# A change to a kernel

A Trainium2 kernel in Tile. Each change is traced through the code before it is run; then its result is given, and at the end why.

## The inputs

From the reference program:

~~~python
D_MODEL = 1024
BATCH = 1
SEQ = 256
DEPTH = 2
N_A_LAYERS = DEPTH // 2
N_B_LAYERS = DEPTH - N_A_LAYERS
N_DENSE_FFN = (DEPTH + 1) // 2
N_MOE_FFN = DEPTH // 2
D_RNN = D_MODEL
RNN_BLOCKS = 8
RNN_BLOCK_W = D_RNN // RNN_BLOCKS
CONV_W = 4
LRU_C = 8.0
MEM_TOKENS = 256
MEM_HEADS = 4
MEM_HEAD_DIM = D_MODEL // 8
MEM_W = MEM_HEADS * MEM_HEAD_DIM
DIFF_HEADS = 8
DIFF_HEAD_DIM = D_MODEL // 16
DIFF_V_DIM = 2 * DIFF_HEAD_DIM
DIFF_QK_W = DIFF_HEADS * 2 * DIFF_HEAD_DIM
DIFF_V_W = DIFF_HEADS * DIFF_V_DIM
Q_BLOCK = 128
FFN_DIM = (7 * D_MODEL) // 2
N_EXPERTS = 8
TOP_K = 2
EXPERT_DIM = FFN_DIM
MOE_BLOCK = 256
LN_EPS = 1e-5
DEEPNORM_ALPHA = (2.0 * DEPTH) ** 0.25
DEEPNORM_BETA = (8.0 * DEPTH) ** -0.25
kernel_name = "yoco_rglru_diffattn_moe_deepnorm"
~~~

The reference program's inputs, by name, type and shape:

~~~text
x: float32 [1, 256, 1024]
mem: float32 [1, 256, 1024]
a_w_in: float32 [1, 1024, 2560]
a_conv_w: float32 [1, 4, 1024]
a_conv_b: float32 [1, 1024]
a_w_rgate: float32 [1, 8, 128, 128]
a_b_rgate: float32 [1, 1024]
a_w_igate: float32 [1, 8, 128, 128]
a_b_igate: float32 [1, 1024]
a_lambda: float32 [1, 1024]
a_w_out: float32 [1, 1536, 1024]
w_kv_shared: float32 [1024, 2048]
b_w_q: float32 [1, 1024, 1536]
b_lambda: float32 [1, 4, 64]
b_subln_g: float32 [1, 128]
b_w_out: float32 [1, 1536, 1024]
mem_w_kv: float32 [2, 1024, 1024]
ffn_w13: float32 [1, 1024, 7168]
ffn_w2: float32 [1, 3584, 1024]
moe_router: float32 [1, 1024, 8]
moe_w13: float32 [1, 8, 1024, 7168]
moe_w2: float32 [1, 8, 3584, 1024]
ln_g: float32 [2, 2, 1024]
ln_b: float32 [2, 2, 1024]
~~~

## The kernel

This version passes the check below. Parts that the changes do not touch are left out, as marked.

~~~python
import math
from collections import deque
from contextlib import ExitStack
import concourse.bass as bass
import concourse.tile as tile
from concourse import mybir
from concourse.bass import ds
from concourse._compat import with_exitstack
F32 = mybir.dt.float32
F32R = mybir.dt.float32r
BF16 = mybir.dt.bfloat16
I32 = mybir.dt.int32
AF = mybir.ActivationFunctionType
OP = mybir.AluOpType
AX = mybir.AxisListType
ET = mybir.EngineType
T = 256
D = 1024
KT = D // 128
FFN = 3584
NE = 8
ALPHA = 4.0 ** 0.25
EPS = 1e-5
LAM_INIT = 0.8 - 0.6 * math.exp(-0.3)
BIG = 1.0e6
NJ = FFN // 512
N_RAW = 4
N_PARTS = 5
N_EARLY = 4
class Stream:
    def __init__(self, nc, free, room):
        self.nc, self.free, self.room = nc, deque(free), deque(room)
        self.todo, self.loaded, self.ready, self.hold = deque(), deque(), deque(), False
        self.known, self.half, self.pair = False, None, None
    def add(self, ap, a, b, cols=False, whole=False):
        self.todo.append((ap, a, b, cols, whole))
    def add_plain(self, dst, src):
        self.todo.append((src, dst, None, None, None))
    def load(self):
        while self.todo and (self.todo[0][2] is None or self.free):
            if callable(self.todo[0][0]) and not self.known:
                return
            ap, a, b, cols, whole = self.todo.popleft()
            if b is None:
                self.nc.sync.dma_start(a, ap)
                continue
            slot = self.free.popleft()
            pool, name, again = slot
            v = pool.tile([128, 2048], F32, name=name)[:, :a * b].rearrange("p (a b) -> p a b", a=a)
            self.nc.sync.dma_start(v, ap() if callable(ap) else ap)
            self.loaded.append(([v] if whole else self.halves(v, cols), cols, whole, slot))
    @staticmethod
    def halves(v, cols):
        a, b = v.shape[1:]
        if a == 1:
            return [v]
        return [v[:, :, h * b // 2:(h + 1) * b // 2] if cols else v[:, h * a // 2:(h + 1) * a // 2] for h in range(2)]
    def back(self, place):
        pool, name, again = place
        if again is self.room or again is True and type(name) is tuple:
            self.room.append((pool, name if type(name) is tuple else (name,), True))
        elif again:
            self.free.append(place)
    def uses(self, slots):
        return any(slot in slots for slot in list(self.free) + [l[3] for l in self.loaded] +
                   ([self.half[3]] if self.half else []))
    def tiles(self, place, n, m, parts):
        pool, names, _ = place
        if len(names) == 2:
            return [pool.tile([128, n, m], F32R, name=name) for name in names]
        t = pool.tile([128, 2048], F32R, name=names[0])[:, :parts * n * m]
        return t.rearrange("p (s a b) -> s p a b", s=parts, a=n)
    def split(self):
        nc = self.nc
        self.load()
        while self.room and not self.hold and (self.loaded or self.half):
            place = self.room.popleft()
            if self.half:
                hi, src, cols, slot, first, whole = self.half
                self.half = None
                lo = self.tiles(place, *src.shape[1:], 1)[0]
                nc.vector.tensor_sub(lo, src, hi.bitcast(F32))
                self.back(slot)
                pieces = list(zip(self.halves(hi, cols), self.halves(lo, cols)))
                pieces = [(*w, (first, place) if w is pieces[-1] else ()) for w in pieces]
                if whole == "pair" and not self.pair:
                    self.pair = pieces
                else:
                    if self.pair:
                        pieces = [w for two in zip(self.pair, pieces) for w in two]
                        self.pair = None
                    self.ready += pieces
            else:
                todo, cols, whole, slot = self.loaded[0]
                src = todo.pop(0)
                if not todo:
                    self.loaded.popleft()
                if whole:
                    hi = self.tiles(place, *src.shape[1:], 1)[0]
                    nc.scalar.activation(hi, src, AF.Copy)
                    self.half = hi, src, cols, slot, place, whole
                else:
                    if not todo:
                        self.back(slot)
                    hi, lo = self.tiles(place, *src.shape[1:], 2)
                    nc.scalar.activation(hi, src, AF.Copy)
                    nc.vector.tensor_sub(lo, src, hi.bitcast(F32))
                    self.ready.append((hi, lo, (place,)))
            self.load()
    def take(self, n):
        self.split()
        got = [self.ready.popleft() for _ in range(n)]
        for _, _, places in got:
            for place in places:
                self.back(place)
        return [g[:2] for g in got]
    def get(self):
        return self.take(1)[0]
@with_exitstack
def trunk(ctx, tc, x, mem, a_w_in, a_conv_w, a_conv_b, a_w_rgate, a_b_rgate, a_w_igate, a_b_igate,
# ... lines 121 to 123 left out
    PE, ACT, DVE, POOL, SP = nc.tensor, nc.scalar, nc.vector, nc.gpsimd, nc.sync
    const = ctx.enter_context(tc.tile_pool(name="const", bufs=1))
    rawp = ctx.enter_context(tc.tile_pool(name="raw", bufs=1))
    parts = ctx.enter_context(tc.tile_pool(name="parts", bufs=1))
    res = ctx.enter_context(tc.tile_pool(name="res", bufs=1))
    xr = ctx.enter_context(tc.tile_pool(name="xr", bufs=1))
    small = ctx.enter_context(tc.tile_pool(name="small", bufs=2))
    psum = ctx.enter_context(tc.tile_pool(name="psum", bufs=4, space=bass.MemoryType.PSUM))
    ctx.enter_context(tc.manual_schedule())
    def bank():
        return psum.tile([128, 512], F32, name="mm")
    turn_ = [0]
    def banks(which=None):
        turn_[0] ^= 1
        a = psum.tile([128, 1024], F32, name=f"acc{turn_[0] if which is None else which}", bufs=1)
        return [a[:, :512], a[:, 512:]]
    side, in_turn = deque(), [1]
    def tick(n=1):
        for _ in range(n):
            while side:
                g = side.popleft()
                try:
                    next(g)
                    side.append(g) if in_turn else side.appendleft(g)
                    break
                except StopIteration:
                    pass
    def drain(g=None):
        if g is None:
            while side:
                tick()
        else:
            for _ in g:
                pass
    def wslice(w, r0, nk, c0, nco):
        return w[r0:r0 + nk * 128, c0:c0 + nco].rearrange("(k p) f -> p k f", p=128)
    PLACE = {0: [(0, 0, 64)], 1: [(1, 0, 128), (1, 128, 8)], 5: [(5, 0, 64)], 6: [(6, 0, 64)], 7: [(7, 0, 64)]}
    for p in range(2, 5):
        PLACE[p] = [(p, 0, 128)]
    ids = {}
    def stages(p):
        for j in range(NJ + 1):
            if j < NJ:
                yield (p, "g", j)
                yield (p, "u", j)
            if j:
                yield (p, "w", j - 1)
    def chain(*places):
        out_ = []
        for p in places:
            s_ = list(stages(p))
            out_ = out_[:-1] + s_[:2] + out_[-1:] + s_[2:] if out_ else s_
        return out_
    def merge(a, b):
        out_, i = [], 0
        for n, x_ in enumerate(a):
            out_.append(x_)
            k = (n + 1) * len(b) // len(a)
            out_ += b[i:k]
            i = k
        return out_
    def join(a, b):
        return a[:-1] + b[:2] + a[-1:] + b[2:]
# ... lines 187 to 192 left out
    def expert_id(p):
        if p not in ids:
            ids[p] = nc.values_load(
                ord_i[0:1, p - 1:p], engines=[ET.SP], min_val=0, max_val=NE - 1,
                skip_runtime_bounds_check_because="one of the numbers 1 to 7, taken by a permutation")
        return ids[p]
    def stage_loads(seq, moving=()):
        def rows_(w, p, r0, nk, c0, n):
            if p == 0:
                return wslice(w[0, 0], r0, nk, c0, n)
            return lambda: w[0, ds(expert_id(p), 1), r0:r0 + nk * 128, c0:c0 + n].rearrange(
                "o (k p) f -> p (o k) f", p=128)
# ... lines 205 to 214 left out
    gl = res.tile([128, KT, T], F32, name="h0")
    x_t = res.tile([128, 2, D], F32, name="h1")
    for t in range(2):
        SP.dma_start(x_t[:, t], x[0, t * 128:(t + 1) * 128, :])
    def stream():
        return Stream(nc, [(rawp, f"raw{i}", True) for i in range(N_RAW)],
                      [(parts, (f"part{i}",), True) for i in range(N_PARTS)])
    st = stream()
    def add_w(w, c0, n):
        for i in range(n):
            st.add(wslice(w, 0, KT, c0 + i * 256, 256), 8, 256, True)
    def add_t(w, c0):
        for k in range(2):
            st.add(wslice(w, k * 512, 4, c0, 512), 4, 512)
    def add_rows(w, r0, n):
        for i in range(n):
            st.add(wslice(w, r0 + i * 256, 2, 0, D), 2, D)
# ... lines 232 to 234 left out
    st.late = len(st.todo)
# ... lines 236 to 259 left out
    jp = const.tile([128, 128], I32, name="jp")
    POOL.iota(jp, pattern=[[1, 128]], base=0, channel_multiplier=-1)
    rt = const.tile([128, KT, NE], F32, name="rt")
    POOL.dma_start(rt, moe_router[0].rearrange("(k p) e -> p k e", p=128))
    ident = const.tile([128, 128], F32, name="ident")
    DVE.tensor_scalar(ident, jp, 0.0, None, op0=OP.is_equal)
    before = const.tile([128, 128], BF16, name="before")
    DVE.tensor_scalar(before, jp, 0.0, None, op0=OP.is_gt)
    ones = const.tile([128, 128], BF16, name="ones")
    DVE.memset(ones, 1.0)
    slots = const.tile([128, 320], F32, name="slots")
    POOL.iota(slots, pattern=[[1, 320]], base=0, channel_multiplier=0, allow_small_or_imprecise_dtypes=True)
    b_rt = const.tile([128, NE], F32, name="b_rt")
    halves = const.tile([128, 8], F32, name="halves")
    DVE.memset(halves, -0.5)
    def keep_warm(n):
        p = bank().rearrange("p (a b) -> p a b", a=4)
        for _ in range(n):
            PE.matmul(p, lhsT=ones, rhs=ones[:, None].to_broadcast([128, 4, 128]), start=True, stop=True)
    def transpose_split(src, hi, lo, t):
        for h in range(2):
            p = bank().rearrange("p (k c) -> p k c", k=4)
            for k in range(4):
                PE.transpose(p[:, k], src[:, (4 * h + k) * 128:(4 * h + k + 1) * 128], ident)
            c = slice(t * 128, (t + 1) * 128)
            ACT.activation(hi[:, 4 * h:4 * h + 4, c], p, AF.Copy)
            DVE.tensor_sub(lo[:, 4 * h:4 * h + 4, c], p, hi[:, 4 * h:4 * h + 4, c].bitcast(F32))
    def feature_major(src, ts):
        for t in ts:
            if t is not None:
                transpose_split(src[:, t], x_hi, x_lo, t)
                st.hold = t == 0
            yield
    def mm3(o, l_hi, l_lo, r_hi, r_lo, start, stop):
        PE.matmul(o, lhsT=l_hi, rhs=r_hi, start=start, stop=False)
        PE.matmul(o, lhsT=l_hi, rhs=r_lo, start=False, stop=False)
        PE.matmul(o, lhsT=l_lo, rhs=r_hi, start=False, stop=stop)
    def w_piece(a_hi, a_lo):
        p = bank().rearrange("p (m c) -> p m c", m=2)
        for m in range(2):
            w_hi, w_lo = st.get()
            for k in range(KT):
                mm3(p[:, m], w_hi[:, k], w_lo[:, k], a_hi[:, k], a_lo[:, k], k == 0, k == KT - 1)
            if m == 0:
                tick()
        return p
    def t_pieces(a_hi, a_lo, per=1):
        p = [bank() for _ in range(2)]
        for h in range(4):
            w_hi, w_lo = st.get()
            for t in range(2):
                c = slice(t * 128, (t + 1) * 128)
                for k in range(2):
                    mm3(p[t], a_hi[:, 2 * h + k, c], a_lo[:, 2 * h + k, c], w_hi[:, k], w_lo[:, k],
                        h == 0 and k == 0, h == 3 and k == 1)
            if h < 3:
                tick(per)
        return p
    def rows_part(acc, w, l_hi, l_lo, kt, toks, first, last):
        w_hi, w_lo = w
        for t in toks:
            c = slice(t * 128, (t + 1) * 128)
            for h in range(2):
                f = slice(h * 512, (h + 1) * 512)
                mm3(acc[t][h], l_hi[:, kt, c], l_lo[:, kt, c], w_hi[:, 0, f], w_lo[:, 0, f], first, last)
    def load_gb(gb, layer, i):
        for s, v in enumerate((ln_g, ln_b)):
            row = v[layer, i:i + 1, :]
            POOL.dma_start(gb[:, s], row.to_broadcast([128, D]) if hasattr(row, "to_broadcast") else row)
        return gb
    def ln_head(r, gb):
        stats = small.tile([128, 2, 6], F32, name="stats")
        for h in range(2):
            DVE.bn_stats(stats[:, h], r[:, h * 512:(h + 1) * 512])
        mv = small.tile([128, 2], F32, name="mv")
        DVE.bn_aggr(mv, stats)
        var = small.tile([128, 1], F32, name="var")
        DVE.tensor_scalar(var, mv[:, 1:2], EPS, None, op0=OP.add)
        rstd = small.tile([128, 1], F32, name="rstd", bufs=3)
# ... lines 339 to 343 left out
    def ln_tail(r, rstd, gb, dst):
        for h in range(2):
            f = slice(h * 512, (h + 1) * 512)
            DVE.scalar_tensor_tensor(dst[:, f], r[:, f], rstd, gb[:, 1, f], op0=OP.mult, op1=OP.add)
    def ln_rows(r, gb, dst):
        ln_tail(r, ln_head(r, gb), gb, dst)
    def residual(r, acc_t, h_t):
        for h in range(2):
            f = slice(h * 512, (h + 1) * 512)
            DVE.scalar_tensor_tensor(r[:, f], h_t[:, f], ALPHA, acc_t[h], op0=OP.mult, op1=OP.add)
        return r
    pa = ExitStack()
    act = pa.enter_context(tc.tile_pool(name="act", bufs=1))
    x_hi = xr.tile([128, KT, T], F32R, name="x_hi")
    x_lo = xr.tile([128, KT, T], F32R, name="x_lo")
    vec = act.tile([128, 73], F32, name="vec")
    k1 = act.tile([128, 4, T], F32, name="k1")
    v1 = act.tile([128, 2, 512], F32, name="v1")
    def mem_attention(at, nb, turned, q, k, v, go, kept):
        p, sm = {}, {}
        pts = [a.rearrange("p (h m t) -> p h m t", h=2, m=2) for a in turned]
        mx, pair = {}, {}
        def scores(h0):
            pair[h0] = banks()
            mx[h0] = at.tile([128, 2, 2], F32, name="mx")
            for i in range(2):
                s = pair[h0][i].rearrange("p (t m) -> p t m", t=2)
                for t in range(2):
                    PE.matmul(s[:, t], lhsT=q[:, h0 + i, t * 128:(t + 1) * 128], rhs=k[:, h0 + i],
                              start=True, stop=True)
            for i in range(2):
                DVE.tensor_reduce(mx[h0][:, i], pair[h0][i].rearrange("p (t m) -> p t m", t=2), axis=AX.X, op=OP.max)
            DVE.tensor_scalar(mx[h0], mx[h0], -(128.0 ** -0.5), None, op0=OP.mult)
        def expo(h0):
            p[h0] = at.tile([128, D], F32, name="mem_t", bufs=nb).rearrange("p (i t m) -> p i t m", i=2, t=2)
            sm[h0] = at.tile([128, 2, 2], F32, name="sm")
            for i in range(2):
                for t in range(2):
                    ACT.activation(p[h0][:, i, t], pair[h0][i][:, t * T:(t + 1) * T], AF.Exp,
                                   bias=mx[h0][:, i, t:t + 1], scale=128.0 ** -0.5,
                                   accum_out=sm[h0][:, i, t:t + 1])
        def normalize(h0):
            DVE.reciprocal(sm[h0], sm[h0])
            for i in range(2):
                for t in range(2):
                    DVE.tensor_scalar(p[h0][:, i, t], p[h0][:, i, t], sm[h0][:, i, t:t + 1], None, op0=OP.mult)
        def turn(h0):
            pair[h0] = [bank(), bank()]
            for i in range(2):
                pt = pair[h0][i].rearrange("p (m t) -> p m t", m=2)
                for t in range(2):
                    for m in range(2):
                        PE.transpose(pt[:, m, t * 128:(t + 1) * 128], p[h0][:, i, t, m * 128:(m + 1) * 128], ident)
        def keep(h0):
            for i in range(2):
                ACT.activation(pts[h0 // 2][:, i], pair[h0][i].rearrange("p (m t) -> p m t", m=2), AF.Copy)
        def apply(h0):
            o = bank().rearrange("p (i t) -> p i t", i=2)
            for i in range(2):
                h = h0 + i
                for m in range(2):
                    PE.matmul(o[:, i], lhsT=v[:, m, h * 128:(h + 1) * 128], rhs=pts[h0 // 2][:, i, m],
                              start=m == 0, stop=m == 1)
            c = slice(8 + h0, 10 + h0)
            ACT.activation(cat_hi[:, c], o, AF.Copy)
            DVE.tensor_sub(cat_lo[:, c], o, cat_hi[:, c].bitcast(F32))
# ... lines 410 to 434 left out
    mp = memp.enter_context(tc.tile_pool(name="memp", bufs=1))
    mem_hi = mp.tile([128, KT, T], F32R, name="mem_hi")
    mem_lo = mp.tile([128, KT, T], F32R, name="mem_lo")
    catp = ExitStack()
    cp = catp.enter_context(tc.tile_pool(name="cat", bufs=1))
    cat_hi = cp.tile([128, 12, T], F32R, name="cat_hi")
    cat_lo = cp.tile([128, 12, T], F32R, name="cat_lo")
    l0 = ExitStack()
    lp = l0.enter_context(tc.tile_pool(name="l0", bufs=1))
    lt = l0.enter_context(tc.tile_pool(name="l0t", bufs=2))
    rows = lp.tile([73, 128], F32, name="rows")
# ... lines 446 to 453 left out
    w_ri = lp.tile([128, 2, 8, 128], F32, name="w_ri")
    mem_t = [lt.tile([128, D], F32, name="mem_t") for _ in range(2)]
# ... lines 456 to 471 left out
    sp8 = lp.tile([128, 8], F32, name="sp8")
    nsp8 = lp.tile([128, 8], F32, name="nsp8")
    q0 = lp.tile([128, 4, T], F32, name="q0")
    def vectors():
        p = bank()
        PE.transpose(p[:, :73], rows, ident[:73, :73])
        DVE.tensor_copy(vec, p[:, :73])
    def softplus():
        lam = vec[:, 56:64]
        m, e, d, s, s2, q = (lp.tile([128, 8], F32, name=f"sp{i}") for i in range(6))
        DVE.tensor_scalar(e, lam, -1.0, None, op0=OP.mult)
        DVE.tensor_scalar(m, e, 0.0, None, op0=OP.max)
        DVE.tensor_tensor(e, e, lam, op=OP.min)
        ACT.activation(e, e, AF.Exp)
        yield
        DVE.tensor_scalar(d, e, 2.0, None, op0=OP.add)
# ... lines 488 to 497 left out
        DVE.scalar_tensor_tensor(q, q, 1.0, s, op0=OP.add, op1=OP.mult)
        DVE.scalar_tensor_tensor(q, q, 2.0, m, op0=OP.mult, op1=OP.add)
        DVE.tensor_scalar(sp8, q, 8.0, None, op0=OP.mult)
# ... lines 501 to 503 left out
    def rnn_half(n0, zp):
        u = lp.tile([128, 4, T], F32, name="u")
        ga = lp.tile([128, 4, T], F32, name="ga")
        gi = lp.tile([128, 4, T], F32, name="gi")
        th = zp[:, :, 0:T]
        def conv(k):
            f = n0 + k
            DVE.tensor_scalar(u[:, k], zp[:, k, 0:T], vec[:, f:f + 1], vec[:, 32 + f:33 + f],
                              op0=OP.mult, op1=OP.add)
            for j in range(1, 4):
                DVE.scalar_tensor_tensor(u[:, k], zp[:, k, j:j + T], vec[:, 8 * j + f:8 * j + f + 1], u[:, k],
                                         op0=OP.mult, op1=OP.add)
        def gates(k):
            f = n0 + k
            p = bank().rearrange("p (g t) -> p g t", g=2)
            for g in range(2):
                PE.matmul(p[:, g], lhsT=w_ri[:, g, f], rhs=u[:, k], start=True, stop=True)
            ACT.activation(ga[:, k], p[:, 0], AF.Sigmoid, bias=vec[:, 40 + f:41 + f])
            ACT.activation(gi[:, k], p[:, 1], AF.Sigmoid, bias=vec[:, 48 + f:49 + f])
        def decay(k):
            f = n0 + k
            ACT.activation(ga[:, k], ga[:, k], AF.Exp, scale=nsp8[:, f:f + 1])
            DVE.tensor_mul(gi[:, k], gi[:, k], u[:, k])
            a2 = lt.tile([128, T], F32, name="a2")
            ACT.activation(a2, ga[:, k], AF.Square)
            DVE.scalar_tensor_tensor(th[:, k], a2, 1.0, th[:, k], op0=OP.add, op1=OP.mult)
# ... lines 530 to 561 left out
    def rec_half(half):
        zp = lp.tile([128, 4, T + 3], F32, name="zp")
# ... lines 564 to 592 left out
    ma = mem_attention(lt, 2, [lp.tile([128, 1024], F32, name=f"pts{i}") for i in range(2)], q0, k1, v1, lambda: bool(got_v), kept)
# ... lines 594 to 612 left out
        st.hold = True
# ... lines 614 to 617 left out
    h1 = res.tile([128, 2, D], F32, name="h0")
    for t, r, gb in w_out(lambda: load_gb(lp.tile([128, 2, D], F32, name="w_ri"), 0, 0),
                          (0, 1, 2, 3, 8, 9, 10, 11, 4, 5, 6, 7), {8: ma, 4: r1}, x_t,
                          lambda: lt.tile([128, D], F32, name="mem_t"),
# ... lines 622 to 632 left out
    dp = dn.enter_context(tc.tile_pool(name="dn", bufs=2))
    lnp = dn.enter_context(tc.tile_pool(name="ln1", bufs=2))
    dp1 = dn.enter_context(tc.tile_pool(name="dn1", bufs=1))
    gb = load_gb(dp1.tile([128, 2, D], F32, name="gb"), 0, 1)
    acc = [banks() for _ in range(2)]
    hid = {}
    def swiglu_pair(j, i):
        if i == 0:
            hid[j] = (dp.tile([128, 4, T], F32R, name="h_hi"), dp.tile([128, 4, T], F32R, name="h_lo"))
        g = w_piece(x_hi, x_lo)
        s = dp.tile([128, 2, T], F32, name="s")
        ACT.activation(s, g, AF.Silu)
        v = w_piece(x_hi, x_lo)
        DVE.tensor_mul(s, s, v)
        a, b = hid[j]
        c = slice(2 * i, 2 * i + 2)
        ACT.activation(a[:, c], s, AF.Copy)
        DVE.tensor_sub(b[:, c], s, a[:, c].bitcast(F32))
# ... lines 651 to 658 left out
    st.hold = True
    h2 = res.tile([128, 2, D], F32, name="h1")
    for t in range(2):
        for k in range(4):
            rows_part(acc, w[k], *hid[NJ - 1], k, (t,), False, k == 3)
        r = residual(lnp.tile([128, D], F32, name="r"), acc[t], h1[:, t])
# ... lines 665 to 672 left out
    cp = catp.enter_context(tc.tile_pool(name="cat1", bufs=1))
    cat_hi = cp.tile([128, 12, T], F32R, name="cat_hi")
    cat_lo = cp.tile([128, 12, T], F32R, name="cat_lo")
    l1 = ExitStack()
    lp = l1.enter_context(tc.tile_pool(name="l1", bufs=1))
    l1t = ExitStack()
    lt = l1t.enter_context(tc.tile_pool(name="l1t", bufs=2))
    kd = lp.tile([128, 8, T], F32, name="kd")
    qd = lp.tile([128, 8, T], F32, name="qd")
    vd = lp.tile([128, 2, D], F32, name="vd")
    q1 = lp.tile([128, 4, T], F32, name="q1")
    wt = lp.tile([128, 8, 384], F32, name="wt")
# ... lines 685 to 689 left out
    dist = lp.tile([128, 384], BF16, name="dist")
    DVE.tensor_add(dist, nd, mask)
    tilt = lp.tile([128, 8, 128], BF16, name="tilt")
    for h in range(8):
        DVE.tensor_scalar(tilt[:, h], ident, 2.0 ** (2 - h), None, op0=OP.mult)
    lv = lp.tile([128, 4, 64], F32, name="lv")
    POOL.dma_start(lv.rearrange("p a b -> p (a b)"),
                   b_lambda[0].rearrange("a b -> (a b)")[None, :].to_broadcast([128, 256]))
    nlam = lp.tile([128, 1], F32, name="nlam")
    gsub = lp.tile([128, 1], F32, name="gsub")
    def lam():
        t2 = lp.tile([128, 2, 64], F32, name="t2")
        DVE.tensor_mul(t2, lv[:, 0:4:2], lv[:, 1:4:2])
        s2 = lp.tile([128, 2], F32, name="s2")
        DVE.tensor_reduce(s2, t2, axis=AX.X, op=OP.add)
# ... lines 705 to 712 left out
    EX, SM = {}, {}
    SPAN = (slice(0, 128), slice(128, 384))
    def diff_scores(h):
        b = PB[h] = banks()
        for c in range(2):
            PE.matmul(b[c][:, :384], lhsT=tilt[:, h], rhs=dist, start=True, stop=False)
        for t in range(2):
            for c in range(2):
                r = slice(c * 64, (c + 1) * 64)
                PE.matmul(b[c][:, SPAN[t]], lhsT=qd[r, h, t * 128:(t + 1) * 128], rhs=kd[r, h, :128 * (t + 1)],
                          start=False, stop=t == 1)
    MX, PB = {}, {}
    def diff_max(h):
        mx = MX[h] = lt.tile([128, 2, 2], F32, name="mx2")
        for c in range(2):
            for t in range(2):
                DVE.tensor_reduce(mx[:, t, c:c + 1], PB[h][c][:, SPAN[t]], axis=AX.X, op=OP.max)
        DVE.tensor_scalar(mx, mx, -(64.0 ** -0.5), None, op0=OP.mult)
    def diff_exp(h):
        mx, b = MX[h], PB[h]
        s = EX[h] = lt.tile([128, D], F32, name="mem_t", bufs=4)[:, :768].rearrange("p (c k) -> p c k", c=2)
        sm = SM[h] = lt.tile([128, 2, 2], F32, name="sm2")
        for t in range(2):
            for c in range(2):
                ACT.activation(s[:, c, SPAN[t]], b[c][:, SPAN[t]], AF.Exp, bias=mx[:, t, c:c + 1], scale=64.0 ** -0.5,
                               accum_out=sm[:, t, c:c + 1])
    def diff_weights(h):
        s, sm = EX[h], SM[h]
        DVE.reciprocal(sm, sm)
        DVE.tensor_scalar(sm[:, :, 1:2], sm[:, :, 1:2], nlam, None, op0=OP.mult)
        for t in range(2):
            ks = SPAN[t]
            DVE.tensor_scalar(s[:, 0, ks], s[:, 0, ks], sm[:, t, 0:1], None, op0=OP.mult)
            DVE.scalar_tensor_tensor(s[:, 0, ks], s[:, 1, ks], sm[:, t, 1:2], s[:, 0, ks], op0=OP.mult, op1=OP.add)
    def diff_turn(h):
        PB[h] = bank()[:, :384]
        for b in range(3):
            PE.transpose(PB[h][:, b * 128:(b + 1) * 128], EX[h][:, 0, b * 128:(b + 1) * 128], ident)
# ... lines 751 to 770 left out
    def diff_out(h0):
# ... lines 772 to 774 left out
        def turn(t, sq):
            p = bank().rearrange("p (i e) -> p i e", i=4)
            for i in range(4):
                PE.transpose(p[:, i], sq[:, i], ident)
            og = lt.tile([128, 4, 128], F32, name="og", bufs=1)
            ACT.activation(og, p, AF.Copy, scale=gsub)
            c = slice(t * 128, (t + 1) * 128)
            ACT.activation(cat_hi[:, h0:h0 + 4, c], og, AF.Copy)
            DVE.tensor_sub(cat_lo[:, h0:h0 + 4, c], og, cat_hi[:, h0:h0 + 4, c].bitcast(F32))
        for t in range(2):
# ... lines 785 to 794 left out
            sq = lt.tile([128, 4, 128], F32, name="sq")
            ACT.activation(sq, o.rearrange("p (i e) -> p i e", i=4), AF.Square)
            ms = lt.tile([128, 4], F32, name="ms")
            DVE.tensor_reduce(ms, sq, axis=AX.X, op=OP.add)
            DVE.tensor_scalar(ms, ms, 1.0 / 128.0, EPS, op0=OP.mult, op1=OP.add)
            POOL.tensor_tensor(ms, ms, halves[:, 0:4], op=OP.pow)
            DVE.tensor_tensor(sq, o.rearrange("p (i e) -> p i e", i=4),
                              ms[:, :, None].to_broadcast([128, 4, 128]), op=OP.mult)
# ... lines 803 to 805 left out
        for t in range(2):
            turn(t, turns[t])
            yield
    for i in range(2):
# ... lines 810 to 827 left out
    for c in range(2):
# ... lines 829 to 835 left out
        tick()
    st.free += [(xr, "x_hi", True), (xr, "x_lo", st.room)]
    for item in stage_loads(moe_seq, (1,)):
        st.add(*item)
    rr = lp.tile([128, 2, D], F32, name="qd")
    rr = [rr[:, t] for t in range(2)]
    h3 = res.tile([128, 2, D], F32, name="h0")
    ahead = []
    for t, r, gb in w_out(lambda: load_gb(lp.tile([128, 2, D], F32, name="kd"), 1, 0),
                          (8, 9, 10, 11, 0, 1, 2, 3, 4, 5, 6, 7), {0: outs[0], 4: outs[1]}, h2,
                          lambda: rr.pop(0)):
        ahead.append((r, ln_head(r, gb)))
        if t == 0:
            ln_tail(*ahead[0], gb, h3[:, 0])
    l1t.close()
    hp = ctx.enter_context(tc.tile_pool(name="hp", bufs=1, side="right"))
    st.free += [(hp, "h3_hi", False), (hp, "h3_lo", False)]
    st.load()
    hT = lp.tile([128, 2, KT, 128], F32, name="vd")
    lgp = bank()[:, :16].rearrange("p (t e) -> p t e", t=2)
    for t in range(2):
# ... lines 857 to 864 left out
        if t:
            ln_tail(*ahead[1], gb, h3[:, 1])
    l1.close()
    catp.close()
    pa.close()
    mo = ctx.enter_context(tc.tile_pool(name="mo", bufs=1))
    mw = ctx.enter_context(tc.tile_pool(name="mw", bufs=2))
    late = {}
    def mt():
        if "mt" not in late:
            assert not st.uses(early)
            ep.close()
            late["mt"] = ctx.enter_context(tc.tile_pool(name="mt", bufs=2))
        return late["mt"]
    st.hold = False
    st.room.append((res, ("h1",), True))
    ep = ExitStack()
    rp = ep.enter_context(tc.tile_pool(name="early", bufs=1))
    early = [(rp, f"e{i}", False) for i in range(N_EARLY)]
    st.free += early
    st.load()
    S = lambda n, *shape: mo.tile([128, *shape], F32, name=n)
# ... lines 887 to 895 left out
        DVE.tensor_reduce(mr, l, axis=AX.X, op=OP.max)
        c = S(f"c{r}", 2, 8)
        DVE.tensor_tensor(c, l, bc(mr), op=OP.is_equal)
        DVE.scalar_tensor_tensor(c, c, -8.0, i8, op0=OP.mult, op1=OP.add)
        mn = S(f"mn{r}", 2)
        DVE.tensor_reduce(mn, c, axis=AX.X, op=OP.min)
        DVE.tensor_tensor(c, c, bc(mn), op=OP.is_equal)
# ... lines 903 to 907 left out
    mb = mo.tile([128, 2, 8], BF16, name="mb")
# ... lines 909 to 917 left out
    DVE.tensor_add(val, val, ct[:, :16].rearrange("p (t e) -> p t e", t=2))
    rank = S("rank", 2, 8)
    gate = S("gate", 2, 8)
    disp = mo.tile([128, 2, 7, 128], F32R, name="disp")
    GROUP = ([(0, 0, 64)], [(1, 0, 128)], [(1, 128, 8), (7, 0, 64)], [(6, 0, 64), (5, 0, 64)],
             [(2, 0, 128)], [(3, 0, 128)], [(4, 0, 128)])
    where = {b: (g, 64 * i) for g, bs in enumerate(GROUP) for i, b in enumerate(bs)}
    where[1, 128, 8] = 2, 24
    def dispatch(b, rank=rank):
        p, base, n = b
        g, c = where[b]
        for t in range(2):
            if n == 8:
                DVE.tensor_scalar(disp[:, t, g, 0:64], slots[:, 0:64], -1.0, None, op0=OP.is_equal)
                DVE.tensor_scalar(disp[:, t, g, c + n:c + 2 * n], slots[:, base:base + n], rank[:, t, p:p + 1], None,
                                  op0=OP.is_equal)
            DVE.tensor_scalar(disp[:, t, g, c:c + n], slots[:, base:base + n], rank[:, t, p:p + 1], None,
                              op0=OP.is_equal)
    dispatch((0, 0, 64), val)
    ord_i = mo.tile([1, NE - 1], I32, name="ord_i")
    cs_i = mo.tile([1, NE + 1], I32, name="cs_i")
    fold = mo.tile([128, 64], F32, name="fold")
    POOL.tensor_add(fold, ident[:, 0:64], ident[:, 64:128])
    y = h3
    h3_parts = []
    def plan():
        d = S("d", 2)
# ... lines 945 to 959 left out
        DVE.tensor_reduce(pos, cmp, axis=AX.X, op=OP.add)
# ... lines 961 to 966 left out
        DVE.tensor_reduce(ordr, cmp, axis=AX.X, op=OP.add)
        POOL.tensor_copy(ord_i, ordr[0:1])
        st.known = True
        yield
        tmp = S("tmp", 2, q, q)
# ... lines 972 to 975 left out
        for bs in PLACE.values():
            for b in bs:
                if b[0]:
                    dispatch(b)
            if bs[0][0] % 2:
                yield
# ... lines 982 to 1000 left out
        yield
        room = S("room", NE)
        for p in range(NE):
            POOL.memset(room[:, p:p + 1], float(sum(b[2] for b in PLACE[p])))
        POOL.tensor_sub(cs, cs, room)
        over = S("over", 1)
        DVE.tensor_reduce(over, cs, axis=AX.X, op=OP.max)
        yield
        DVE.tensor_scalar(over, over, 0.0, None, op0=OP.max)
        DVE.tensor_scalar(cs, cs, 0.0, None, op0=OP.max)
# ... lines 1011 to 1013 left out
        h3_parts.extend(hp.tile([128, 2, D], F32R, name=f"h3_{s}") for s in ("hi", "lo"))
        hi, lo = h3_parts
        for t in range(2):
            ACT.activation(hi[:, t], h3[:, t], AF.Copy)
            DVE.tensor_sub(lo[:, t], h3[:, t], hi[:, t].bitcast(F32))
            yield
        for t in range(2):
            ACT.activation(y[:, t], h3[:, t], AF.Copy, scale=ALPHA)
            yield
    class Block:
        def __init__(self, b):
            self.key, (self.place, self.base, self.n) = b, b
            self.group, self.col = where[b]
            self.wide = self.n == 128
            self.cols = (0, 64) if self.n == 8 else (self.col, self.n)
            self.rows = 64 if self.n == 8 else 128
            self.bank = int(self.place in (0, 5, 6, 7))
            self.h, self.ready = {}, False
        def room(self, shape, dtype, name):
            if "mt" in late or not st.uses(early):
                pool, bufs = mt(), {"hs": 4}.get(name, 2)
            else:
                pool, name = mw, {"xs": "ys0", "gs": "sg", "us": "sg", "sh": "y_hi", "hs": "hd"}[name]
                bufs = 1 if name[0] == "y" else 2
            return pool.tile(shape, dtype, name=name, bufs=bufs)
    quick, slow, beat = deque(), deque(), [0]
    def step(q):
        while q:
            try:
                next(q[0])
                return
            except StopIteration:
                q.popleft()
    def beat_():
        beat[0] += 1
        step(quick)
        if beat[0] % 2 or beat[0] < 4 * head:
            step(slow)
    def gather_first(b):
        b.x = b.room([128, KT, 128], F32R, "xs")
        for k0, n in ((0, 2), (2, 2), (4, 4)):
            p = bank()[:, :n * 64].rearrange("p (k c) -> p k c", k=n)
            for k in range(n):
                f = slice((k0 + k) * 128, (k0 + k + 1) * 128)
                for t in range(2):
                    PE.matmul(p[:, k], lhsT=h3[:, t, f], rhs=disp[:, t, b.group, 0:64].bitcast(F32),
                              start=t == 0, stop=t == 1)
            hi, lo = [b.x[:, k0:k0 + n, c:c + 64] for c in (0, 64)]
            ACT.activation(hi, p, AF.Copy)
            DVE.tensor_sub(lo, p, hi.bitcast(F32))
    moving = []
    def gather(g0, wide, blocks):
        yield from gather_(g0, wide, blocks)
        for b in blocks:
            b.ready = True
    def gather_(g0, wide, blocks):
        for b in blocks:
            if b.place == 1 and b.base == 0:
                moving.append(mw.tile([128, KT, 2, 136], F32R, name="xg"))
            elif b.n == 8:
                pass
            elif b.wide:
                b.x = mw.tile([128, 2, KT, 128], F32R, name="xg").rearrange("p s k c -> s p k c")
            else:
                b.x = b.room([128, KT, 128], F32R, "xs")
        ng = 1 if wide else 2
        for k2 in range(KT // 2):
            for s, src in enumerate(h3_parts):
                p = bank()[:, :ng * 256].rearrange("p (k g c) -> p k g c", k=2, g=ng)
                for k in range(2):
                    f = slice((2 * k2 + k) * 128, (2 * k2 + k + 1) * 128)
                    for t in range(2):
                        PE.matmul(p[:, k], lhsT=src[:, t, f], rhs=disp[:, t, g0:g0 + ng], start=t == 0, stop=t == 1)
                for b in blocks:
                    i = p[:, :, b.group - g0, b.col:b.col + b.n]
# ... lines 1089 to 1095 left out
                yield
    def project(o, b, w, kts, w_hi, w_lo, first, last):
        for i, kt in enumerate(kts):
            a, z = first and i == 0, last and i == len(kts) - 1
            for h in range(len(o)):
                f = slice(h * 512, (h + 1) * 512)
                if b.wide:
                    mm3(o[h], w[0][:, kt], w[1][:, kt], w_hi[:, i, f], w_lo[:, i, f], a, z)
                else:
                    PE.matmul(o[h], lhsT=w[:, kt], rhs=w_hi[:, i, f], start=a, stop=False)
                    PE.matmul(o[h], lhsT=w[:, kt], rhs=w_lo[:, i, f], start=False, stop=z)
    def hidden(b, j):
        yield
        if b.wide:
# ... lines 1110 to 1114 left out
            if (b.place, j) == (4, NJ - 1):
                hd = [mt().tile([128, 4, 128], F32R, name="hs", bufs=4) for _ in range(2)]
            else:
                hd = mw.tile([128, 2, 4, 128], F32R, name="hd").rearrange("p s i c -> s p i c")
# ... lines 1119 to 1135 left out
    def back(b, pool, dtype=F32R, name="dt", bufs=1):
        pt = bank()[:b.rows, :T]
        c, n = b.cols
        for t in range(2):
            for r in range(0, b.rows, n):
                PE.matmul(pt[r:r + n, t * 128:(t + 1) * 128],
                          lhsT=disp[:, t, b.group, c:c + n].bitcast(F32), rhs=ident, start=True, stop=True)
        dt = pool.tile([128, T], dtype, name=name, bufs=bufs)[:b.rows]
        ACT.activation(dt, pt, AF.Copy)
        return dt
    def onto_y(b, t, h, o):
        f = slice(h * 512, (h + 1) * 512)
        DVE.scalar_tensor_tensor(y[:, t, f], o, gate[:, t, b.place:b.place + 1], y[:, t, f], op0=OP.mult, op1=OP.add)
    def finish(b):
        dt = back(b, mw)
        yield
        for h in range(2):
            a = b.ys[:, h * 512:(h + 1) * 512]
            y_hi = mw.tile([128, 512], F32R, name="y_hi", bufs=1)[:b.rows]
            y_lo = mw.tile([128, 512], F32R, name="y_lo", bufs=1)[:b.rows]
# ... lines 1156 to 1166 left out
    def run_moving(b, rest, kind, j, s):
        x_ = moving[0]
        v = mw.tile([128, 4, 136], F32, name="sg")
        if kind == "g":
            b.sg = v
        else:
            hd = mw.tile([128, 4, 272], F32R, name="hd")
# ... lines 1174 to 1200 left out
    def run_stage(blocks, kind, j, s):
        if kind == "w":
# ... lines 1203 to 1216 left out
            for b in blocks:
                if b is last and j == NJ - 1:
                    return
                if j == 0 and b.apart or j == NJ - 1 and not b.apart:
                    b.ys = (mt() if b.apart or b.bank else mw).tile(
# ... lines 1222 to 1234 left out
        for k in range(4):
            w_hi, w_lo = s.get()
            for b, p in zip(blocks, o):
                project([p], b, b.x, (2 * k, 2 * k + 1), w_hi, w_lo, k == 0, k == 3)
            beat_()
        for b, p in zip(blocks, o):
            if kind == "g":
                if b.wide:
                    b.sg = mw.tile([128, 512], F32, name="sg")
                    ACT.activation(b.sg, p, AF.Silu)
                else:
                    b.gs = b.room([128, 512], F32, "gs")
                    ACT.activation(b.gs, p, AF.Copy)
            else:
                if b.wide:
                    DVE.tensor_mul(b.sg, b.sg, p)
                else:
                    b.us = b.room([128, 512], F32, "us")
                    ACT.activation(b.us, p, AF.Copy)
                quick.append(hidden(b, j))
    def run_experts(seq, blocks, s, hooks):
        for n, (p, kind, j) in enumerate(seq):
            for f in hooks.get((p, kind, j), ()):
                f()
            run_stage(blocks[p], kind, j, s)
    blocks = {p: [Block(b) for b in bs] for p, bs in PLACE.items()}
    last, = blocks[4]
    last.bank = 1
# ... lines 1263 to 1265 left out
    def ask(*a):
        return lambda: slow.append(gather(*a))
    def wait_slow():
        while slow:
            step(slow)
    def gathered(*bs):
        def wait():
            while not all(b.ready for b in bs):
                step(slow)
        return wait
    gb = []
    rows = []
    def late_rows():
        for name, v in (("gs", ln_g), ("us", ln_b)):
            for h in range(2):
                rows.append(mt().tile([128, 512], F32, name=name)[0:1])
                POOL.dma_start(rows[-1], v[1, 1:2, h * 512:(h + 1) * 512])
    def late_gb():
        def spread():
            gb.extend(mt().tile([128, D], F32, name="xs", bufs=2) for _ in range(2))
            for i, row in enumerate(rows):
                p = bank()
                PE.matmul(p, lhsT=slots[0:1, 1:2].to_broadcast([1, 128]), rhs=row, start=True, stop=True)
                yield
                ACT.activation(gb[i // 2][:, i % 2 * 512:(i % 2 + 1) * 512], p, AF.Copy)
        slow.append(spread())
    hooks = {
        (2, "g", 0): [gathered(*blocks[2])],
# ... lines 1294 to 1302 left out
        (4, "g", 3): [late_gb],
        (4, "u", NJ - 1): [wait_slow, lambda: setattr(last, "dt", back(last, mt(), F32, "sh", 2))],
    }
    slow += [plan(), gather(4, True, blocks[2])]
# ... lines 1307 to 1310 left out
    with tc.If(more > 0):
        rooms = {p: sum(b[2] for b in bs) for p, bs in PLACE.items()}
        most = {p: T if p < 2 else 2 * T // p for p in PLACE}
        for p, base in ((p, base) for p in PLACE for base in range(rooms[p], most[p], 128)):
            c = nc.values_load(cs_i[0:1, p:p + 1], min_val=0, max_val=2 * T,
                               skip_runtime_bounds_check_because="a count of at most 256 tokens")
            with tc.If(c > base - rooms[p]):
                key = (p, base, 128)
                where[key] = (0, 0)
                dispatch(key)
                b = Block(key)
                b.bank = 0
                for _ in gather(0, True, [b]):
                    pass
                ids.clear()
                seq = chain(p)
                s2 = stream()
                s2.known = True
                for item in stage_loads(seq):
                    s2.add(*item)
# ... lines 1331 to 1334 left out
    ys = [mt().tile([128, 512], F32, name=n) for n in ("gs", "us")]
# ... lines 1336 to 1345 left out
    def rstd(var):
        r = small.tile([128, 1], F32, name="rstd", bufs=3)
        POOL.tensor_tensor(r, var, halves[:, 0:1], op=OP.pow)
        return r
    stats = small.tile([128, 2, 6], F32, name="stats")
    for h in range(2):
        DVE.bn_stats(stats[:, h], y[:, 0, fs[h]])
    mv = [small.tile([128, 2], F32, name="mv") for _ in range(2)]
    DVE.bn_aggr(mv[0], stats)
    var = [small.tile([128, 1], F32, name="var") for _ in range(2)]
    DVE.tensor_scalar(var[0], mv[0][:, 1:2], EPS, None, op0=OP.add)
    dev = [rstd(var[0])]
    scrap = mt().tile([128, D], F32, name="ys1", bufs=1)
    less = small.tile([128, 1], F32, name="rstd", bufs=3)
# ... lines 1360 to 1371 left out
_INS = ["x", "mem", "a_w_in", "a_conv_w", "a_conv_b", "a_w_rgate", "a_b_rgate", "a_w_igate", "a_b_igate",
        "a_lambda", "a_w_out", "w_kv_shared", "b_w_q", "b_lambda", "b_subln_g", "b_w_out", "mem_w_kv",
        "ffn_w13", "ffn_w2", "moe_router", "moe_w13", "moe_w2", "ln_g", "ln_b"]
def kernel(**inputs):
# ... lines 1376 to 1380 left out
    for name in _INS:
        a = _np.ascontiguousarray(inputs[name])
        arrays[f"in_{name}"] = a
        args.append(nc.dram_tensor(f"in_{name}", a.shape, mybir.dt.from_np(a.dtype), kind="ExternalInput").ap())
    args.append(nc.dram_tensor("out_0", (1, T, D), F32, kind="ExternalOutput").ap())
# ... lines 1386 to 1390 left out
~~~

## The check

Each version is built for the chip and then run in the instruction-level simulator with its race detector on. The run must end, and the outputs must be finite and agree with the reference within bounds. A version can fail by a data race, a semaphore race, a deadlock, NaN or inf, wrong values, a read of memory that it has not written, or a refusal by the build. The simulator fills memory that was never written with NaN and refuses most reads of bytes that still belong to an earlier tile. Tile gives a tile its slot at its first write; tiles of one tag take their slots in the order in which the code first writes them, while other ready work may be reordered; a deadlock over slots is found when the kernel is built.

## Change 1, to the kernel above

~~~diff
--- before.py
+++ after.py
@@ -31,7 +31,7 @@
     def __init__(self, nc, free, room):
         self.nc, self.free, self.room = nc, deque(free), deque(room)
         self.todo, self.loaded, self.ready, self.hold = deque(), deque(), deque(), False
-        self.known, self.half, self.pair = False, None, None
+        self.known, self.half, self.turn, self.uppers = False, None, 0, deque()
     def add(self, ap, a, b, cols=False, whole=False):
         self.todo.append((ap, a, b, cols, whole))
     def add_plain(self, dst, src):
@@ -48,7 +48,7 @@
             pool, name, again = slot
             v = pool.tile([128, 2048], F32, name=name)[:, :a * b].rearrange("p (a b) -> p a b", a=a)
             self.nc.sync.dma_start(v, ap() if callable(ap) else ap)
-            self.loaded.append(([v] if whole else self.halves(v, cols), cols, whole, slot))
+            self.loaded.append(([v] if whole is True else self.halves(v, cols), cols, whole, slot))
     @staticmethod
     def halves(v, cols):
         a, b = v.shape[1:]
@@ -63,48 +63,75 @@
             self.free.append(place)
     def uses(self, slots):
         return any(slot in slots for slot in list(self.free) + [l[3] for l in self.loaded] +
-                   ([self.half[3]] if self.half else []))
+                   ([self.half[3]] if self.half else []) + [u[3] for u in self.uppers])
     def tiles(self, place, n, m, parts):
         pool, names, _ = place
         if len(names) == 2:
             return [pool.tile([128, n, m], F32R, name=name) for name in names]
         t = pool.tile([128, 2048], F32R, name=names[0])[:, :parts * n * m]
         return t.rearrange("p (s a b) -> s p a b", s=parts, a=n)
+    def piece(self):
+        todo, cols, whole, slot = self.loaded[0]
+        if whole == "pair":
+            if len(self.loaded) < 2:
+                return None
+            second = self.loaded[1]
+            first, self.turn = self.turn == 0, 1 - self.turn
+            if first:
+                src = todo.pop(0)
+                return src, cols, whole, None if todo else slot
+            src = second[0].pop(0)
+            if second[0]:
+                return src, cols, whole, None
+            self.loaded.popleft()
+            self.loaded.popleft()
+            return src, cols, whole, second[3]
+        src = todo.pop(0)
+        if not todo:
+            self.loaded.popleft()
+        return src, cols, whole, None if todo else slot
+    def upper(self):
+        src, _, whole, slot = self.piece()
+        assert whole is False
+        place = self.room.popleft()
+        hi, lo = self.tiles(place, *src.shape[1:], 2)
+        self.nc.scalar.activation(hi, src, AF.Copy)
+        self.uppers.append((hi, lo, src, slot, place))
+    def lower(self):
+        hi, lo, src, slot, place = self.uppers.popleft()
+        self.nc.vector.tensor_sub(lo, src, hi.bitcast(F32))
+        if slot:
+            self.back(slot)
+        self.ready.append((hi, lo, (place,)))
     def split(self):
         nc = self.nc
         self.load()
         while self.room and not self.hold and (self.loaded or self.half):
-            place = self.room.popleft()
             if self.half:
-                hi, src, cols, slot, first, whole = self.half
+                hi, src, cols, slot, first = self.half
                 self.half = None
+                place = self.room.popleft()
                 lo = self.tiles(place, *src.shape[1:], 1)[0]
                 nc.vector.tensor_sub(lo, src, hi.bitcast(F32))
                 self.back(slot)
                 pieces = list(zip(self.halves(hi, cols), self.halves(lo, cols)))
-                pieces = [(*w, (first, place) if w is pieces[-1] else ()) for w in pieces]
-                if whole == "pair" and not self.pair:
-                    self.pair = pieces
-                else:
-                    if self.pair:
-                        pieces = [w for two in zip(self.pair, pieces) for w in two]
-                        self.pair = None
-                    self.ready += pieces
+                self.ready += [(*w, (first, place) if w is pieces[-1] else ()) for w in pieces]
             else:
-                todo, cols, whole, slot = self.loaded[0]
-                src = todo.pop(0)
-                if not todo:
-                    self.loaded.popleft()
-                if whole:
+                got = self.piece()
+                if not got:
+                    break
+                src, cols, whole, slot = got
+                place = self.room.popleft()
+                if whole is True:
                     hi = self.tiles(place, *src.shape[1:], 1)[0]
                     nc.scalar.activation(hi, src, AF.Copy)
-                    self.half = hi, src, cols, slot, place, whole
+                    self.half = hi, src, cols, slot, place
                 else:
-                    if not todo:
-                        self.back(slot)
                     hi, lo = self.tiles(place, *src.shape[1:], 2)
                     nc.scalar.activation(hi, src, AF.Copy)
                     nc.vector.tensor_sub(lo, src, hi.bitcast(F32))
+                    if slot:
+                        self.back(slot)
                     self.ready.append((hi, lo, (place,)))
             self.load()
     def take(self, n):
@@ -849,7 +876,8 @@
             ln_tail(*ahead[0], gb, h3[:, 0])
     l1t.close()
     hp = ctx.enter_context(tc.tile_pool(name="hp", bufs=1, side="right"))
-    st.free += [(hp, "h3_hi", False), (hp, "h3_lo", False)]
+    once = [(hp, "h3_hi", False), (hp, "h3_lo", False)]
+    st.free += once
     st.load()
     hT = lp.tile([128, 2, KT, 128], F32, name="vd")
     lgp = bank()[:, :16].rearrange("p (t e) -> p t e", t=2)
@@ -864,6 +892,10 @@
         keep_warm((6, 15)[t])
         if t:
             ln_tail(*ahead[1], gb, h3[:, 1])
+            st.lower()
+        else:
+            for _ in range(3):
+                st.upper()
     l1.close()
     catp.close()
     pa.close()
@@ -915,6 +947,7 @@
         PE.matmul(ct[:, 16:24], lhsT=ones, rhs=mb[:, t], start=t == 0, stop=t == 1)
     val = S("val", 2, 8)
     DVE.tensor_scalar(val, mb, -BIG, BIG, op0=OP.mult, op1=OP.add)
+    st.lower()
     DVE.tensor_add(val, val, ct[:, :16].rearrange("p (t e) -> p t e", t=2))
     rank = S("rank", 2, 8)
     gate = S("gate", 2, 8)
@@ -934,6 +967,7 @@
             DVE.tensor_scalar(disp[:, t, g, c:c + n], slots[:, base:base + n], rank[:, t, p:p + 1], None,
                               op0=OP.is_equal)
     dispatch((0, 0, 64), val)
+    st.lower()
     ord_i = mo.tile([1, NE - 1], I32, name="ord_i")
     cs_i = mo.tile([1, NE + 1], I32, name="cs_i")
     fold = mo.tile([128, 64], F32, name="fold")
@@ -973,12 +1007,22 @@
             POOL.tensor_tensor(tmp[:, t], sel, val[:, t, None, 1:].to_broadcast([128, q, q]), op=OP.mult)
         DVE.tensor_reduce(rank[:, :, 1:], tmp, axis=AX.X, op=OP.add)
         yield
+        dispatch(*PLACE[2])
+        yield
+        while st.uses(once):
+            yield
+        h3_parts.extend(hp.tile([128, 2, D], F32R, name=f"h3_{s}") for s in ("hi", "lo"))
+        hi, lo = h3_parts
+        for t in range(2):
+            ACT.activation(hi[:, t], h3[:, t], AF.Copy)
+            DVE.tensor_sub(lo[:, t], h3[:, t], hi[:, t].bitcast(F32))
+            yield
+        yield from gather(4, True, blocks[2])
         for bs in PLACE.values():
             for b in bs:
-                if b[0]:
+                if b[0] not in (0, 2):
                     dispatch(b)
-            if bs[0][0] % 2:
-                yield
+                    yield
         g1 = S("g1", 2)
         POOL.tensor_scalar(g1, d, 1.0, None, op0=OP.add)
         DVE.reciprocal(g1, g1)
@@ -1011,12 +1055,6 @@
         POOL.tensor_copy(cs_i[:, :NE], cs[0:1])
         POOL.tensor_copy(cs_i[:, NE:], over[0:1])
         yield
-        h3_parts.extend(hp.tile([128, 2, D], F32R, name=f"h3_{s}") for s in ("hi", "lo"))
-        hi, lo = h3_parts
-        for t in range(2):
-            ACT.activation(hi[:, t], h3[:, t], AF.Copy)
-            DVE.tensor_sub(lo[:, t], h3[:, t], hi[:, t].bitcast(F32))
-            yield
         for t in range(2):
             ACT.activation(y[:, t], h3[:, t], AF.Copy, scale=ALPHA)
             yield
@@ -1303,7 +1341,7 @@
         (4, "g", 3): [late_gb],
         (4, "u", NJ - 1): [wait_slow, lambda: setattr(last, "dt", back(last, mt(), F32, "sh", 2))],
     }
-    slow += [plan(), gather(4, True, blocks[2])]
+    slow.append(plan())
     run_experts(moe_seq, blocks, st, hooks)
     wait_slow()
     more = nc.values_load(cs_i[0:1, NE:NE + 1], min_val=0, max_val=2 * T,
~~~

### Trace

1. Hunks in order.
- `Stream.__init__`: `pair` is replaced by `turn` and `uppers`.
- `load`: "pair" items are now cut into halves, since the test is `whole is True`.
- `uses`: also looks at `u[3]` of `uppers`.
- `piece`, `upper` and `lower` are new. `split` takes its source from `piece()`, and "pair" leaves the `half` path. Tags `part*` and `raw*`.
- `once` names the two `hp` slots `h3_hi` and `h3_lo`.
- Router loop: three `st.upper()` at t = 0 and one `st.lower()` at t = 1. Two more `lower()` follow, after `val` and after `dispatch((0, 0, 64), val)`.
- `plan`: dispatches place 2 early, waits on `st.uses(once)`, splits h3, gathers block 2, then dispatches the rest. The old split of h3 is removed.
- `slow` starts with `plan()` only.

2. Does the pair order survive? Before, items A and B gave `[w for two in zip(self.pair, pieces) for w in two]`, that is A0, B0, A1, B1. Now `turn` is 0, so A pops A0. Then turn 1 pops B0; `second[0]` is still non-empty, so the slot is None. Turn 0 pops A1 and returns A's slot, because `None if todo else slot` sees an empty list. Turn 1 pops B1, both entries are popped, and B's slot `second[3]` is returned. A remains at `loaded[0]` with an empty list between the last two calls. A reload of its raw slot only appends at the end of `loaded`, so indices 0 and 1 stay A and B. The order is identical.

3. Does a half fit its place? A half of 2048 words is 1024, and `tiles(place, ..., 2)` asks for `[:, :2*n*m]` = 2048, the whole place. Each place yields one hi/lo piece and goes back in `take` through `(place,)`. The raw slot goes back only after the DVE subtraction has been emitted, so the next load into it follows both readers in program order. ScalarE writes hi as F32R in SBUF and VectorE subtracts from SBUF operands, as in the unpaired path.

4. Can `piece()` return None and leave `take` with an empty `ready`? That needs fewer than two items loaded. `split` calls `self.load()` before the loop and after each piece. One lone pair item holds one slot of at least four raw ones, so the second loads unless it is callable with `known` false. Which items carry "pair" is in left-out lines. For a pair inside one stage both items share a place, hence the same callability. No printed line shows a shortage.

5. `upper()` three times at t = 0. It needs an entry in `loaded` with `whole is False` and three places. Every `w_out` item has been taken by then; the MoE items were added after `st.free += [(xr, "x_hi", True), ...]`, and `st.load()` ran after `once`. Whether stage_loads gives False for the first items is partly left out; the assert is not judged. The pieces are item 0 half 1 (slot), item 1 half 0 (None), item 1 half 1 (slot).

6. Order in `ready`. The three `lower()` pop from the left, giving the same order as `split` would. Would a `split` fall between an upper and a lower, putting a later piece ahead? Between the router loop and `dispatch((0, 0, 64), val)` the printed lines call only `st.load()`, which does not touch `ready`. All three lowers precede any printed `take`. `hi` is written by ScalarE before DVE reads it; Tile tracks that dependency. `lower` comes after `l1.close()`, but the tiles belong to `parts`, raw or `xr`, none of which closes.

7. `back(slot)` in the first and third lower. If the slot is `x_lo`, `again is self.room` sends it to the room as `(name,)`, as before. If it is one of `once`, False drops it. While held in `uppers` it is covered by the extended `uses`. An omission there would have let `plan` take `h3_hi` under a pending reader; the added term closes it.

8. `dispatch(*PLACE[2])` expands to `dispatch((2, 0, 128))`; `where` gives group 4, column 0. It reads `rank[:, t, 2:3]`, and the line before, `DVE.tensor_reduce(rank[:, :, 1:], tmp, ...)`, writes ranks 1 to 7. `gather(4, True, blocks[2])` reads `disp[:, t, 4:5]`, exactly those 128 columns, both t. PSUM shape is 2·1·128 = 256 words of one bank. `blocks` and `gather` are closures defined before `plan()` is first stepped.

9. `h3_parts` reuse of the `hp` slots. The wait `while st.uses(once): yield` releases once neither slot is in `free`, `loaded`, `half` or `uppers`, hence after the last raw reader is emitted. ScalarE's write then depends only on earlier instructions, so no slot cycle. Could `gathered(*blocks[2])`, which calls `step(slow)` with no `take`, spin forever? That needs a `once` slot still in use at (2, "g", 0). Slots are popped FIFO from `free`; place 0's weights are 21 stages of two 2048-word items, 42 loads, against roughly a dozen slots. The `once` slots are drained in the first few stages. The exact `moe_seq` is left out, so how many of these loads come before place 2 is not shown.

10. What did the removed order guarantee? `y = h3` is scaled in place by `ACT.activation(y[:, t], h3[:, t], AF.Copy, scale=ALPHA)`. The split of h3 still precedes it within the generator, so hi and lo hold unscaled h3. Formerly `gathered(*blocks[2])` implied that all of `plan` was finished, including `gate` and the scaling. Now it implies only the gather. `onto_y` of place 0 reads `gate` and accumulates onto y, so a late scaling would multiply its output too.

11. Count the steps. Printed yields: known, rank, place 2, two splits, eight in the gather (4 `k2` × 2 sources), seven dispatches, a few around `cs`, two scalings: about 25 to 30, plus a handful unseen. `beat_` steps `slow` at least every odd beat, every beat below `4 * head`. The g and u stages of place 0 alone give 14·4 = 56 beats, and the w stages may add more. `finish` for place 0 comes only after (0, "w", 6), which comes behind (2, "g", 0) and (2, "u", 0). So at least 28 steps plus the head's extra ones are available, more if w stages beat. It appears to fit, but no printed line enforces it; `head` and the hooks are left out.

12. Other gathers requested with `ask` are appended to `slow` behind `plan()`, since `step` runs only `q[0]`. So the disp columns for places 1 and 3 to 7 are written before their gathers. The order (1, 128, 8) before (7, 0, 64) in group 2 is kept: zero columns 0:64, then 24:32 and 32:40, then 64:128.

13. Weighing. No certain fault follows. The riskiest new access is ScalarE's write of `h3_hi` over a stream slot, closed by `while st.uses(once): yield` together with the `uppers` term. The leftover risks are y scaling later than the first `onto_y` (wrong values), and an unseen `whole` flag tripping the assert. The forecast is a pass.

Verdict before the run: it passes the check (chance of passing: 77 in 100).

### Result

The version passed the check. It also gave the right result on a Trainium2 chip.

## Why change 1 passed

A near version deadlocked:

~~~text
DeadlockException: Deadlock detected!
Tile h3_hi_5588 (needed by I-5590, InstActivation from kernel.py::1014) is waiting for a slot of tag 'h3_hi' (without tag= or offset=, a tile's tag is its name) of pool 'hp' (bufs=1); all of that tag's slots are held by h3_hi_5334.
Tile x_hi_5671 (needed by I-5672, InstDMACopy from kernel.py::50) is waiting for a slot of tag 'x_hi' (without tag= or offset=, a tile's tag is its name) of pool 'xr' (bufs=1); all of that tag's slots are held by x_hi_5424.
If the tiles on a line above must be live at the same time, raise bufs= for their tag or give some of them another tag.
  line 1421, in kernel: with tile.TileContext(nc) as tc:
~~~

From that version to this one:

~~~diff
--- before.py
+++ after.py
@@ -877,5 +877,6 @@
     l1t.close()
     hp = ctx.enter_context(tc.tile_pool(name="hp", bufs=1, side="right"))
-    st.free += [(hp, "h3_hi", False), (hp, "h3_lo", False)]
+    once = [(hp, "h3_hi", False), (hp, "h3_lo", False)]
+    st.free += once
     st.load()
     hT = lp.tile([128, 2, KT, 128], F32, name="vd")
@@ -1009,4 +1010,6 @@
         dispatch(*PLACE[2])
         yield
+        while st.uses(once):
+            yield
         h3_parts.extend(hp.tile([128, 2, D], F32R, name=f"h3_{s}") for s in ("hi", "lo"))
         hi, lo = h3_parts
~~~

The most fragile point is where `plan` now splits h3. The old code did it near the end of `plan`, before the scaling of y; the new code does it right after the early dispatch of place 2. `h3_hi` and `h3_lo` are also one-time raw slots of the stream, with one buffer each. ScalarE writes the new `h3_hi` tile and also performs the `AF.Copy` that reads a raw tile.

If the new write is emitted while a loaded raw tile still has unemitted splits, the write waits for a slot whose remaining readers come later. `while st.uses(once): yield` prevents this: `uses` searches `free`, `loaded` and `half`, so the tile is requested only after the last split of both slots is emitted.

The near version lacks exactly `once` and that loop. Its message says I-5590, an `InstActivation`, waits for tag `h3_hi`, held by `h3_hi_5334`. The holder is the raw weight tile that `load` made, since only `load` and the `h3_parts` line make tiles of that tag. The second line, a DMA waiting for `x_hi` held by `x_hi_5424`, is likely a later load whose holder's readers are queued behind the blocked activation.

The deciding rule comes from the message and the code: with one buffer, a tag's next tile needs the previous one's readers to be able to finish.

The trace in hindsight. Step 9 decided it: it names the wait and the emission of the last raw reader.

Step 6 is false in "`lower` comes after `l1.close()`": the first of the three stands in the router loop before that close; two follow it.

Step 7 is false in "would have let `plan` take `h3_hi` under a pending reader": all three `lower()` calls precede `slow.append(plan())`, so `uppers` is empty by then. Step 13 repeats that credit.

Steps 4 and 5 rest on the unseen `whole` flags, and 9 and 11 on the unprinted `moe_seq` and `head`. The pass settles the assert and the y scaling for the tested input. Counts of 42 loads, 56 beats and about 25 printed yields hold.

To carry over. When a split or copy is moved earlier and its destination tag is also a single-buffer stream slot, check that a line holds back the new tile until every reader of the old one has been emitted.
